# A change to a kernel

A Trainium2 kernel in Tile for eight cores. Each change is traced through the code before it is run; then its result is given, and at the end why.

## The inputs

From the reference program:

~~~python
D_MODEL = 1024
BATCH = 1
SEQ = 512
DEPTH = 2
RET_HEADS = 4
RET_QK_DIM = 128
RET_V_DIM = 256
MLSTM_HEADS = 4
MLSTM_QK_DIM = 128
MLSTM_V_DIM = 256
CONV_WIDTH = 4
CHUNK = 128
D_FF = -(-8 * D_MODEL // (3 * 256)) * 256
ROPE_BASE = 10000.0
NORM_EPS = 1e-5
DEEPNORM_ALPHA = (2 * DEPTH) ** 0.25
DEEPNORM_BETA = (8 * DEPTH) ** -0.25
RET_QK = RET_HEADS * RET_QK_DIM
RET_V = RET_HEADS * RET_V_DIM
ML_QK = MLSTM_HEADS * MLSTM_QK_DIM
ML_V = MLSTM_HEADS * MLSTM_V_DIM
IN_SIZES = (RET_QK, RET_QK, RET_V, RET_V, 2 * ML_QK, ML_V, ML_V, MLSTM_HEADS, MLSTM_HEADS, D_MODEL, D_MODEL)
IN_BETA = (1.0, 1.0, DEEPNORM_BETA, 1.0, 1.0, DEEPNORM_BETA, 1.0, 1.0, 1.0, 1.0, 1.0)
IN_OFFSETS = tuple(int(o) for o in np.cumsum(IN_SIZES)[:-1])
D_IN = int(sum(IN_SIZES))
kernel_name = "retnet_mlstm_gated_hybrid_deepnorm"
_drawn_inputs = setup_float32
def setup_float32(seed: int = 0) -> dict:
    key = jax.random.key(0)
    ks = jax.random.split(key, 20)
    f32 = jnp.float32
    def nrm(k, shape, scale):
        return jax.random.normal(k, shape, f32) * scale
    x = nrm(ks[0], (BATCH, SEQ, D_MODEL), 1.0)
    col_scale = jnp.concatenate([jnp.full((n,), c, f32) for n, c in zip(IN_SIZES, IN_BETA)])
    w_in = nrm(ks[1], (DEPTH, D_MODEL, D_IN), D_MODEL ** -0.5) * col_scale
    b_if = jnp.concatenate([
        nrm(ks[2], (DEPTH, MLSTM_HEADS), 0.1),
        jnp.linspace(3.0, 6.0, MLSTM_HEADS, dtype=f32)[None, :] + nrm(ks[3], (DEPTH, MLSTM_HEADS), 0.1)], axis=-1)
    b_merge = nrm(ks[4], (DEPTH, 2 * D_MODEL), 0.02)
    conv_w = nrm(ks[5], (DEPTH, CONV_WIDTH, 2 * ML_QK), CONV_WIDTH ** -0.5)
    conv_b = nrm(ks[6], (DEPTH, 2 * ML_QK), 0.02)
    ret_norm_g = 1.0 + nrm(ks[7], (DEPTH, RET_V), 0.02)
    mlstm_norm_g = 1.0 + nrm(ks[8], (DEPTH, ML_V), 0.02)
    w_proj_ret = nrm(ks[9], (DEPTH, RET_V, D_MODEL), RET_V ** -0.5 * DEEPNORM_BETA)
    w_proj_mlstm = nrm(ks[10], (DEPTH, ML_V, D_MODEL), ML_V ** -0.5 * DEEPNORM_BETA)
    w_out = nrm(ks[11], (DEPTH, D_MODEL, D_MODEL), D_MODEL ** -0.5 * DEEPNORM_BETA)
    ln1_g = 1.0 + nrm(ks[12], (DEPTH, D_MODEL), 0.02)
    ln1_b = nrm(ks[13], (DEPTH, D_MODEL), 0.02)
    w_gate_up = nrm(ks[14], (DEPTH, D_MODEL, 2 * D_FF), D_MODEL ** -0.5)
    w_down = nrm(ks[15], (DEPTH, D_FF, D_MODEL), D_FF ** -0.5 * DEEPNORM_BETA)
    ln2_g = 1.0 + nrm(ks[16], (DEPTH, D_MODEL), 0.02)
    ln2_b = nrm(ks[17], (DEPTH, D_MODEL), 0.02)
    return {"x": x, "w_in": w_in, "b_if": b_if, "b_merge": b_merge, "conv_w": conv_w, "conv_b": conv_b,
            "ret_norm_g": ret_norm_g, "mlstm_norm_g": mlstm_norm_g, "w_proj_ret": w_proj_ret,
            "w_proj_mlstm": w_proj_mlstm, "w_out": w_out, "ln1_g": ln1_g, "ln1_b": ln1_b,
            "w_gate_up": w_gate_up, "w_down": w_down, "ln2_g": ln2_g, "ln2_b": ln2_b}
def setup_float32(seed=0):
    import zlib
    import numpy as np
    out = dict(_drawn_inputs(seed))
    spreads = {}
    factors = {'b_merge': 8.0, 'conv_b': 8.0, 'ret_norm_g': 34.419, 'mlstm_norm_g': 35.781}
    for name, (base, spread) in spreads.items():
        noise = np.random.default_rng([zlib.crc32(name.encode()), seed]).standard_normal(out[name].shape)
        drawn = base * np.exp(spread * noise) if base else spread * noise
        out[name] = __import__('jax').numpy.asarray(drawn.astype(out[name].dtype))
    for name, factor in factors.items():
        out[name] = (out[name] * factor).astype(out[name].dtype)
    return out
def setup_inputs():
    return {k: jnp.asarray(v).astype(jnp.bfloat16) for k, v in setup_float32(0).items()}
~~~

## The kernel

This version passes the check below. Parts that the changes do not touch are left out, as marked.

~~~python
from contextlib import ExitStack
import numpy as np
import ml_dtypes
import concourse.bass as bass
from concourse import mybir
BF = mybir.dt.bfloat16
F32 = mybir.dt.float32
AF = mybir.ActivationFunctionType
ALU = mybir.AluOpType
ET = mybir.EngineType
AXES = ("core_a", "core_b", "hbm")
D, S, DEPTH, DFF = 1024, 512, 2, 2816
FS = DFF // 8
EPS = 1e-5
ALPHA = (2 * DEPTH) ** 0.25
KSCALE = 128 ** -0.5
NCH = 2
T = S // NCH
NB = T // 128
JW = (128, 128, FS - 256)
BIG = 1e15
LEAD = 8.0
FILL = 0.75
HC = (slice(0, 256, 2), slice(1, 256, 2), slice(256, FS))
LP_C, LP_B, LP_A = 0.11465077979863966, -3.562333080731679, 8.612738776612549
def input_shard_spec():
    col = (None, None, AXES)
    vec = (None, AXES)
    return {"w_proj_ret": col, "w_proj_mlstm": col, "w_out": col, "w_down": col,
            "ln1_g": vec, "ln1_b": vec, "ln2_g": vec, "ln2_b": vec}
# ... lines 31 to 47 left out
    per = np.zeros((8, 128, 16), np.float32)
# ... lines 49 to 61 left out
class Plan:
    LAT = {"PE": 0.2, "V": 0.13, "A": 0.17, "P": 0.13, "L": 0.9, "E": 0.0, "X": 0.35}
    def __init__(self):
        self.ops, self.lastw, self.readers = [], {}, {}
        self.bias = 0.0
    def op(self, eng, dur, fn, r=(), w=(), alloc=None, after=(), bias=0.0):
        i = len(self.ops)
        deps = set(after)
        for k in r:
            if k in self.lastw:
                deps.add(self.lastw[k])
        for k in w:
            if k in self.lastw:
                deps.add(self.lastw[k])
            deps.update(self.readers.get(k, ()))
        deps.discard(i)
        self.ops.append(dict(eng=eng, dur=dur, fn=fn, deps=deps, alloc=alloc, keys=set(r) | set(w), bias=bias + self.bias))
        for k in r:
            self.readers.setdefault(k, set()).add(i)
        for k in w:
            self.lastw[k] = i
            self.readers[k] = set()
        return i
    def lat(self, a, b):
        ea, eb = self.ops[a]["eng"], self.ops[b]["eng"]
        if ea == eb == "PE":
            return 0.0
        if ea == eb and ea in ("V", "A", "P"):
            return 0.07
        return self.LAT[ea]
# ... lines 92 to 116 left out
        def pe_run(st, work):
            t = st
            while work > 1e-9:
                q = int(t // tick)
                warm1, warm2 = ticks.get(q - 1, 0.0) >= 1.28, ticks.get(q - 2, 0.0) >= 1.28
                slow = (16 / 13 if warm2 else 1.0) if warm1 else 2.0
                d = min(work * slow, (q + 1) * tick - t)
                ticks[q] = ticks.get(q, 0.0) + d / slow
                work -= d / slow
                t += d + 1e-9
            return t
# ... lines 128 to 201 left out
def kernel(tc, ins, outs):
# ... lines 203 to 209 left out
    vec, act, pool_e = nc.vector, nc.scalar, nc.gpsimd
    stt, tts, ttt = vec.scalar_tensor_tensor, vec.tensor_scalar, vec.tensor_tensor
    last_pe = [None]
    def mm(*a, **k):
        last_pe[0] = nc.tensor.matmul(*a, **k)
    def tp(*a):
        last_pe[0] = nc.tensor.transpose(*a)
    with ExitStack() as stack, tc.sbuf_pool(name="sb", bufs=1) as sb, tc.psum_pool(name="ps", bufs=1) as psp, \
            tc.manual_schedule(engines={ET.PE, ET.DVE, ET.Activation, ET.Pool, ET.SP}):
        tiles = {}
        def tl(name, shape, dt=F32):
            if name not in tiles:
                tiles[name] = sb.tile(list(shape), dt, name=name)
            return tiles[name]
# ... lines 224 to 226 left out
        per, vrows, lrows, grows = tl("per", [128, 16]), tl("vrows", [24, 128], BF), tl("lrows", [8, 128], BF), tl("grows", [4, 256], BF)
        m_ml, m_rt, lg = per[:, 0:1], per[:, 1:2], per[:, 2:3]
# ... lines 229 to 262 left out
        for l in range(DEPTH):
            w.append({k: tl(f"w{k}{l}", sh, BF) for k, sh in {
                "if": [128, 8, 8], "qk": [128, 2, 8, 128], "vg": [128, 8, 2, 256], "gab": [128, 2, 8, 128],
                "pr": [128, 4, 2, 128], "pm": [128, 4, 2, 128], "out": [128, 8, 128], "gu": [128, 2, 8, FS],
                "d0": [128, 8, 2, 128], "d2": [128, 8, 128]}.items()})
        loads = []
        for l in range(DEPTH):
            wi = ins["w_in"][l].rearrange("(kt p) c -> p kt c", p=128)
            wg = ins["w_gate_up"][l].rearrange("(kt p) c -> p kt c", p=128)
            wd = ins["w_down"][l].rearrange("(r x) c -> r x c", r=8)
            wl = w[l]
            d = {"if": (wl["if"][:], wi[:, :, 6144:6152], .45)}
            for s in range(2):
                d[f"qk{s}"] = (wl["qk"][:, s], wi[:, :, bass.ds(kind * 3072 + head * 128 + 512 * s, 128)], 1.46)
                d[f"vg{s}"] = (wl["vg"][:, :, s, :], wi[:, :, bass.ds(kind * 3072 + head * 256 + 1024 * (1 + s), 256)], 1.57)
                d[f"gab{s}"] = (wl["gab"][:, s], wi[:, :, bass.ds(pid * 128 + 6152 + 1024 * s, 128)], 1.46)
                for k in range(2):
                    d[f"gu{s}{k}"] = (wl["gu"][:, s, 4 * k:4 * k + 4, :], wg[:, 4 * k:4 * k + 4, bass.ds(pid * FS + DFF * s, FS)], 1.07)
            d["pr"] = (wl["pr"][:], ins["w_proj_ret"][l].rearrange("(r p i) c -> p r i c", p=128, i=2), .77)
            d["pm"] = (wl["pm"][:], ins["w_proj_mlstm"][l].rearrange("(r p i) c -> p r i c", p=128, i=2), .77)
            d["out"] = (wl["out"][:], ins["w_out"][l].rearrange("(kt p) c -> p kt c", p=128), 1.46)
            d["d0"] = (wl["d0"][:], wd[:, 0:256, :].rearrange("r (p i) c -> p r i c", i=2), 1.6)
            d["d2"] = (wl["d2"][0:96], wd[:, 256:FS, :].rearrange("r p c -> p r c"), 1.1)
            loads.append(d)
        idf, tri, cmask = cf[:, 0:128], cf[:, 128:256], cf[:, 256:384]
        P = Plan()
        op = P.op
        psn = {}
        def E(t, k):
            op("E", t, None, w=[k])
        eta = {"qk0": 4.3, "if": 5.2, "qk1": 6.9, "cf": 7.5, "vg0": 9.3, "vg1": 10.9, "x2": 11.7, "x3": 12.5, "gab0": 14, "gab1": 15.5,
               "pr": 17, "pm": 17.8, "out": 19.2, "gu00": 20.3, "gu10": 21.4, "gu01": 22.5, "gu11": 23.6, "d0": 25.2, "d2": 26.3}
        for k in ("qk0", "if", "qk1", "cf", "vg0", "vg1", "x2", "x3", "gab0", "gab1", "pr", "pm", "out", "gu00", "gu10", "gu01", "gu11", "d0", "d2"):
# ... lines 296 to 298 left out
            elif k[0] == "x":
                b = int(k[1])
                nc.sync.dma_start(out=xrow[b], in_=ins["x"][0, b * 128:(b + 1) * 128, :])
                E(eta[k] + 1.0, k)
            else:
                nc.sync.dma_start(out=loads[0][k][0], in_=loads[0][k][1])
                E(eta[k] + 1.0, f"w{k}0")
        E(2.7, "x0")
        E(3.7, "x1")
        for i, nm in enumerate(("ln1_g", "ln1_b", "ln2_g", "ln2_b")):
            nc.sync.dma_start(out=lrows[2 * i:2 * i + 2, :], in_=ins[nm][:, :])
        E(3.0, "cb"), E(4.6, "per"), E(3.7, "bif"), E(7.8, "vrows"), E(13.0, "grows"), E(7.5, "rot"), E(15.5, "xown"), E(28.0, "lrows")
        banks = {"b": [f"b{i}" for i in range(5)], "s": [f"s{i}" for i in range(3)], "t": [f"t{i}" for i in range(4)]}
        bt = {}
        for n in banks["b"]:
            bt[n] = psp.tile([128, 512], F32, name="ps_" + n)
        sbank = psp.tile([128, 512], F32, name="ps_s")
# ... lines 316 to 318 left out
        for q in range(2):
            tbank = psp.tile([128, 1024], BF, name=f"ps_t{q}")
            for h in range(2):
                bt[f"t{2 * h + q}"] = tbank[:, h * 512:(h + 1) * 512]
        def ps(k):
            return bt[P.bank_of["ps:" + k]]
        def pa(kind, k):
            return dict(alloc=(kind, "ps:" + k), w=["ps:" + k])
        ones_b, ones_f, zrow = tl("ones_b", [128, T], BF), tl("ones_f", [128, 128]), tl("zrow", [128, T])
        qkraw, qkf, vt = tl("qkraw", [128, 2, 3 + S], BF), tl("qkf", [128, 2, S], BF), tl("vt", [128, 4, 257], BF)
        op("V", .3, lambda: (vec.memset(ones_b[:], 1.0), vec.memset(ones_f[:], 1.0)), w=["ones"])
        op("V", .3, lambda: (vec.memset(qkraw[:, :, 0:3], 0.0), vec.memset(vt[:, :, 256:257], 1.0), vec.memset(zrow[:], 0.0)), w=["zero"])
        op("A", 1.3, lambda: act.activation(tl("tbl", [1, 8])[:], ones_f[0:1, 0:8], AF.Exp), r=["ones"])
        def warm(k, n):
            def f():
                for _ in range(n):
                    mm(ps(f"warm{k}")[:, 0:T], ones_b[:, 0:128], ones_b[:], start=True, stop=True)
            op("PE", .107 * n, f, r=["ones"], **pa("b", f"warm{k}"))
        warm(0, 16)
        x0_t = w[DEPTH - 1]["vg"][:].rearrange("p k s e -> p (k s e)")
        xT = [[x0_t[:, c * 8 * T:(c + 1) * 8 * T].rearrange("p (k t) -> p k t", k=8) for c in range(NCH)]]
        for l in range(1, DEPTH):
            xT.append([rx[c]["x1"][:] for c in range(NCH)])
        def xtrans(b):
            c, nb = divmod(b, NB)
            for hf in range(2):
                k = f"xt{b}{hf}"
                def f(hf=hf, k=k):
                    for q in range(4):
                        kt = hf * 4 + q
                        tp(ps(k)[:, q * 128:(q + 1) * 128], xrow[b][:, kt * 128:(kt + 1) * 128], idb)
                op("PE", .22, f, r=["cb", f"x{b}"], **pa("t", k))
                dst = xT[0][c][:, hf * 4:hf * 4 + 4, nb * 128:nb * 128 + 128]
                if hf == 0:
                    op("V", .33, lambda dst=dst, k=k: vec.tensor_copy(dst, ps(k)[:].rearrange("p (k t) -> p k t", k=4)), r=["ps:" + k], w=[f"r:x1{c}/{nb}{hf}"])
                else:
                    op("A", .48, lambda dst=dst, k=k: act.copy(dst, ps(k)[:].rearrange("p (k t) -> p k t", k=4)), r=["ps:" + k], w=[f"r:x1{c}/{nb}{hf}"])
        vcl, vc, ng, tmpg, bmh, cwm = tl("vcl", [128, 8]), tl("vc", [128, 24]), tl("ng", [128, DEPTH, 2]), tl("tmpg", [128, 2, 4]), tl("bmh", [128, 4]), tl("cwm", [128, 20])
        cd = tl("cd", [128, DEPTH, 5, 2, 128], BF)
        agb = tl("agb", [128, DEPTH, 4, 128])
        bifc, bifb, bifm, wis, wim = tl("bifc", [128, DEPTH, 2]), tl("bifb", [128, DEPTH, 2], BF), tl("bifm", [128, DEPTH, 2, 4]), tl("wis", [128, DEPTH, 8, 2], BF), tl("wim", [128, 8, 2, 4])
        oneh = per[:, 3:11].rearrange("p (a b) -> p a b", a=2)
        def setup_if(l):
            op("V", .15, lambda: (ttt(out=bifm[:, l], in0=bif[:, l, :].rearrange("p (a b) -> p a b", a=2), in1=oneh, op=ALU.mult),
                                  vec.reduce_sum(bifc[:, l], bifm[:, l], axis=mybir.AxisListType.X),
                                  vec.tensor_copy(bifb[:, l], bifc[:, l])), r=["bif", "per"], w=[f"bifb{l}"])
            op("V", .4, lambda: (ttt(out=wim[:], in0=w[l]["if"][:].rearrange("p k (a b) -> p k a b", a=2), in1=oneh.unsqueeze(1).to_broadcast([128, 8, 2, 4]), op=ALU.mult),
                                 vec.reduce_sum(tl("wisf", [128, 8, 2])[:], wim[:], axis=mybir.AxisListType.X),
                                 vec.tensor_copy(wis[:, l], tl("wisf", [128, 8, 2])[:])), r=["wif%d" % l, "per"], w=[f"wis{l}", "wim"])
        def setup_vc():
            def f():
                tp(ps("vc")[:, 0:24], vrows[0:24, :], idb[0:24, 0:24])
            op("PE", .05, f, r=["cb", "vrows"], **pa("t", "vc"))
            def fg():
                for h in range(2):
                    tp(ps("vg")[:, 4 * h:4 + 4 * h], grows[:, h:256:2], idb[0:4, 0:4])
            op("PE", .1, fg, r=["cb", "grows"], **pa("t", "vg"))
            def g():
                vec.tensor_copy(vc[:], ps("vc")[:, 0:24])
                tts(out=cwm[:], in0=vc[:, 4:24], scalar1=per[:, 14:15], scalar2=None, op0=ALU.mult)
            op("V", .3, g, r=["ps:vc", "per"], w=["vc", "cwm"])
            def g2():
                vch = ps("vg")[:, 0:8].rearrange("p (h a) -> p h a", h=2)
                tts(out=tmpg[:, :, 0:2], in0=vch[:, :, 0:2], scalar1=m_rt, scalar2=0.5, op0=ALU.mult, op1=ALU.mult)
                tts(out=tmpg[:, :, 2:4], in0=vch[:, :, 2:4], scalar1=m_ml, scalar2=0.5, op0=ALU.mult, op1=ALU.mult)
                ttt(out=ng[:].rearrange("p l h -> p h l"), in0=tmpg[:, :, 0:2], in1=tmpg[:, :, 2:4], op=ALU.add)
                tts(out=bmh[:], in0=vc[:, 0:4], scalar1=0.5, scalar2=None, op0=ALU.mult)
            op("V", .7, g2, r=["vc", "per", "ps:vg"], w=["ng", "bmh"])
        def setup_vcl():
            op("PE", .05, lambda: tp(ps("vcl")[:, 0:8], lrows[:, :], idb[0:8, 0:8]), r=["cb", "lrows"], **pa("t", "vcl"))
            op("V", .12, lambda: vec.tensor_copy(vcl[:], ps("vcl")[:, 0:8]), r=["ps:vcl"], w=["vcl"])
        def setup_cd(l):
            cw4 = cwm[:, l * 8:l * 8 + 8].rearrange("p (j s) -> p j s", j=4)
            idx = idb.unsqueeze(1).unsqueeze(1)
            if l == 0:
                for s in range(2):
                    op("V", .75, lambda s=s: ttt(out=cd[:, l, 0:4, s], in0=idb.unsqueeze(1).to_broadcast([128, 4, 128]),
                                                 in1=cw4[:, :, s:s + 1].to_broadcast([128, 4, 128]), op=ALU.mult), r=["cwm", "cb"], w=[f"cd{l}"])
                op("V", .4, lambda: ttt(out=cd[:, l, 4], in0=idb.unsqueeze(1).to_broadcast([128, 2, 128]),
                                        in1=cwm[:, 16 + 2 * l:18 + 2 * l].unsqueeze(2).to_broadcast([128, 2, 128]), op=ALU.mult), r=["cwm", "cb"], w=[f"cd{l}"])
            else:
                for s in range(2):
                    op("P", 1.2, lambda s=s: pool_e.tensor_tensor(out=cd[:, l, 0:4, s], in0=idb.unsqueeze(1).to_broadcast([128, 4, 128]),
                                                                  in1=cw4[:, :, s:s + 1].to_broadcast([128, 4, 128]), op=ALU.mult), r=["cwm", "cb"], w=[f"cd{l}"])
                op("P", .7, lambda: pool_e.tensor_tensor(out=cd[:, l, 4], in0=idb.unsqueeze(1).to_broadcast([128, 2, 128]),
                                                         in1=cwm[:, 16 + 2 * l:18 + 2 * l].unsqueeze(2).to_broadcast([128, 2, 128]), op=ALU.mult), r=["cwm", "cb"], w=[f"cd{l}"])
        def setup_agb(l):
            k = f"agb{l}"
            def f():
                for q in range(4):
                    mm(ps(k)[:, q * 128:(q + 1) * 128], idb[0:8, 2 * q + l:2 * q + l + 1].to_broadcast([8, 128]), lrows[:, :], start=True, stop=True)
            op("PE", .45, f, r=["cb", "lrows"], **pa("b", k))
            sc = 1.0 if l == DEPTH - 1 else ALPHA
            def g():
                act.mul(agb[:, l, 0:2, :], ps(k)[:, 0:256].rearrange("p (k c) -> p k c", k=2), ALPHA)
                act.mul(agb[:, l, 2:4, :], ps(k)[:, 256:512].rearrange("p (k c) -> p k c", k=2), sc)
            op("A", .55, g, r=["ps:" + k], w=[k])
        ax = [tl(f"ax{c}", [128, NB, 128]) for c in range(NCH)]
        def setup_ax(c):
            op("P", .5, lambda: pool_e.tensor_scalar(out=ax[c][:], in0=xown[:, c * NB:(c + 1) * NB, :], scalar1=ALPHA, scalar2=0.0, op0=ALU.mult, op1=ALU.add),
               r=["xown"], w=[f"ax{c}"])
        used = [0]
        def gather(dst, src, cols, r, w_, bias=0.0):
            def f():
                sem = cc.sems[used[0]]
                used[0] += 1
                inc = cc.remote_dma_broadcast_einops(dst, src, remote_sem=sem, repeat="R p f -> S p R f")
                cc.wait_inc(sem, inc, acquire=[dst])
            return op("X", max(.13, cols * .0057), f, r=r, w=w_, bias=bias)
        G, lf, Mb = tl("G", [128, 4]), tl("lf", [128, 4]), [tl(f"Mb{c}", [128, T]) for c in range(NCH)]
        hist = {}
        def xkeys(c):
            return [f"r:x1{c}"] + [f"r:x1{c}/{nb}{hf}" for nb in range(NB) for hf in range(2)]
        def gate_chain(l, c):
            x, b0 = xT[l][c], c * NB
# ... lines 434 to 437 left out
            def f():
                for nb in range(NB):
                    for kt in range(8):
                        mm(ps(k)[:, nb * 2:nb * 2 + 2], x[:, kt, nb * 128:(nb + 1) * 128], wis[:, l, kt, :], start=(kt == 0), stop=False)
                    mm(ps(k)[:, nb * 2:nb * 2 + 2], ones_b[0:1, 0:128], bifb[0:1, l, :], start=False, stop=True)
            op("PE", .55, f, r=xkeys(c) + [f"wis{l}", f"bifb{l}", "ones"], **pa("s", k))
            fp = lambda: pv()[:, :, 1]
            n = lambda s: f"{s}{c}"
            op("V", .13, lambda: (vec.tensor_copy(tl(f"iff{c}", [128, NB, 2])[:], pv())), r=["ps:" + k], w=[n("iff")])
            iff = tl(f"iff{c}", [128, NB, 2])
            fi = iff[:, :, 1]
            op("V", .08, lambda: stt(out=fa[:], in0=fi, scalar=-1.0, in1=fi, op0=ALU.mult, op1=ALU.min), r=[n("iff")], w=[n("fa")])
            op("A", .1, lambda: act.activation(te[:], fa[:], AF.Exp), r=[n("fa")], w=[n("te")])
            op("V", .08, lambda: stt(out=q[:], in0=te[:], scalar=LP_B, in1=te[:], op0=ALU.add, op1=ALU.mult), r=[n("te")], w=[n("q")])
            op("V", .08, lambda: stt(out=y[:], in0=q[:], scalar=LP_A, in1=te[:], op0=ALU.add, op1=ALU.mult), r=[n("q"), n("te")], w=[n("y")])
            op("A", .1, lambda: act.activation(e1[:], y[:], AF.Exp, scale=-LP_C), r=[n("y")], w=[n("e1")])
            op("V", .3, lambda: (tts(out=hh[:], in0=fi, scalar1=0.0, scalar2=1.0, op0=ALU.min, op1=ALU.add),
                                 tts(out=hh[:], in0=hh[:], scalar1=m_ml, scalar2=lg, op0=ALU.mult, op1=ALU.add),
                                 stt(out=hh[:], in0=y[:], scalar=per[:, 13:14], in1=hh[:], op0=ALU.mult, op1=ALU.add),
                                 tts(out=u[:], in0=te[:], scalar1=1.0, scalar2=per[:, 12:13], op0=ALU.add, op1=ALU.mult)),
               r=[n("iff"), n("y"), n("te"), "per"], w=[n("hh"), n("u")])
            op("V", .2, lambda: (ttt(out=ls[:], in0=u[:], in1=e1[:], op=ALU.mult),
                                 ttt(out=lf[:, b0:b0 + NB], in0=ls[:], in1=hh[:], op=ALU.add)),
               r=[n("u"), n("e1"), n("hh")], w=[n("ls"), n("lf")])
            kf = f"cs{l}{c}"
            lsum = tl("lsum", [128, 1])
            if c == 0:
                op("V", .08, lambda: ttt(out=lsum[:], in0=lf[:, 0:1], in1=lf[:, 1:2], op=ALU.add), r=[n("lf")], w=["lsum"])
            def cs():
                p = ps(kf)
                mm(p[:, 0:NB], tri, lf[:, b0:b0 + NB], start=True, stop=False)
                if c:
                    mm(p[:, 0:NB], ones_f[:], lsum[:].to_broadcast([128, NB]), start=False, stop=False)
                mm(p[:, 1:2], ones_f[:], lf[:, b0:b0 + 1], start=False, stop=True)
            op("PE", .3 + .15 * c, cs, r=["cf", "ones", n("lf")] + ["lsum"] * c, **pa("s", kf))
            op("V", .12, lambda: ttt(out=G[:, b0:b0 + NB], in0=iff[:, :, 0], in1=ps(kf)[:, 0:NB], op=ALU.subtract), r=["ps:" + kf, n("iff")], w=[n("G")])
            fs = sm("fs")
            kg = f"pg{l}{c}"
            def rowb():
                for nb in range(NB):
                    mm(ps(kg)[:, nb * 128:(nb + 1) * 128], G[:, b0 + nb:b0 + nb + 1].to_broadcast([128, 128]), idf, start=True, stop=True)
            op("PE", .46, rowb, r=[n("G"), "cf"], **pa("b", kg))
            op("V", .08, lambda: vec.tensor_copy(fs[:], ps(kf)[:, 0:NB]), r=["ps:" + kf], w=[n("fs")])
            init = 0.0 if c == 0 else Mb[c - 1][:, T - 1:T]
            op("V", .62, lambda: vec.tensor_tensor_scan(out=Mb[c][:], data0=ps(kg)[:, 0:T], data1=zrow[:], initial=init, op0=ALU.max, op1=ALU.max),
               r=["ps:" + kg, "zero"] + [f"Mb{d}" for d in range(c)], w=[f"Mb{c}"])
            for nb in range(NB):
                m = b0 + nb
                ar = tl(f"ar{nb}", [128, 128])
                op("V", .27, lambda nb=nb, m=m, ar=ar: stt(out=ar[:], in0=Mb[c][:, nb * 128:(nb + 1) * 128], scalar=G[:, m:m + 1], in1=cmask, op0=ALU.subtract, op1=ALU.max),
                   r=[f"Mb{c}", n("G"), "cf"], w=[f"ar{nb}"])
                op("A", .2, lambda nb=nb, m=m, ar=ar: act.activation(tl(f"dt{c}{m}", [128, T], BF)[:, nb * 128:(nb + 1) * 128], ar[:], AF.Exp, scale=-1.0),
                   r=[f"ar{nb}"], w=[f"dt{c}{m}d"])
            for m in range(b0 + NB):
                lo = max((m - b0 + 1) * 128, 0)
                if lo < T:
                    op("A", .25 if lo else .35, lambda m=m, lo=lo: act.activation(tl(f"dt{c}{m}", [128, T], BF)[:, lo:T], Mb[c][:, lo:T], AF.Exp, bias=G[:, m:m + 1], scale=-1.0),
                       r=[f"Mb{c}"] + [f"G{d}" for d in range(c + 1)], w=[f"dt{c}{m}o"])
            em, fm, mc = sm("em"), sm("fm"), sm("mc")
            for nb in range(NB):
                op("V", .27, lambda nb=nb: stt(out=tl("mj", [128, 128])[:], in0=Mb[c][:, nb * 128:(nb + 1) * 128], scalar=1.0, in1=idf, op0=ALU.mult, op1=ALU.mult, accum_out=mc[:, nb:nb + 1]),
                   r=[f"Mb{c}", "cf"], w=[n("mc") + str(nb)])
            op("V", .1, lambda: ttt(out=fm[:], in0=mc[:], in1=fs[:], op=ALU.add), r=[n("mc") + "0", n("mc") + "1", n("fs")], w=[n("fm")])
            op("A", .1, lambda: act.activation(em[:], fm[:], AF.Exp, scale=-1.0), r=[n("fm")], w=[n("em0")])
            op("V", .08, lambda: tts(out=em[:], in0=em[:], scalar1=BIG, scalar2=None, op0=ALU.min), r=[n("em0")], w=[n("em")])
        def qk_chain(l, c):
            x, t0 = xT[l][c], c * T
            k = f"qk{l}{c}"
            for s in range(2):
                def f(s=s):
                    for kt in range(8):
                        mm(ps(k)[:, s * T:(s + 1) * T], w[l]["qk"][:, s, kt, :], x[:, kt, :], start=(kt == 0), stop=(kt == 7))
                a = pa("b", k) if s == 0 else dict(w=["ps:" + k])
                op("PE", .87, f, r=xkeys(c) + [f"wqk{s}{l}"], **a)
            raw = qkraw[:, :, 3 + t0:3 + t0 + T]
            r3 = lambda kk: ps(kk)[:, 0:2 * T].rearrange("p (s t) -> p s t", s=2)
            op("A", .47, lambda: act.copy(raw, r3(k)), r=["ps:" + k, "zero"], w=[f"raw{c}"])
            bc = lambda i: rot[:, i, t0:t0 + T].unsqueeze(1).to_broadcast([128, 2, T])
            ra, rb, th, si = (tl(f"{n}{c}", [128, 2, T], BF) for n in ("ra", "rb", "thq", "siq"))
            op("P", 1.1, lambda: pool_e.tensor_tensor(out=ra[:], in0=raw, in1=bc(0), op=ALU.mult), r=[f"raw{c}", "rot"], w=[f"ra{c}"])
            kw, kc = f"sw{l}{c}", f"cv{l}{c}"
            def sw():
                for s in range(2):
                    mm(ps(kw)[:, s * T:(s + 1) * T], perm, qkraw[:, s, 3 + t0:3 + t0 + T], start=True, stop=True)
            op("PE", .23, sw, r=["cb", f"raw{c}"], **pa("b", kw))
            def cv():
                for s in range(2):
                    for j in range(4):
                        mm(ps(kc)[:, s * T:(s + 1) * T], cd[:, l, j, s, :], qkraw[:, s, t0 + j:t0 + j + T], start=(j == 0), stop=False)
                    mm(ps(kc)[:, s * T:(s + 1) * T], cd[:, l, 4, s, :], ones_b[:], start=False, stop=True)
            op("PE", 1.09, cv, r=[f"cd{l}", "ones"] + [f"raw{d}" for d in range(c + 1)], **pa("b", kc))
            op("V", .6, lambda: ttt(out=rb[:], in0=r3(kw), in1=bc(1), op=ALU.mult), r=["ps:" + kw, "rot"], w=[f"rb{c}"])
            op("V", .34, lambda: ttt(out=ra[:], in0=ra[:], in1=rb[:], op=ALU.add), r=[f"rb{c}"], w=[f"ra{c}"])
            op("A", .47, lambda: act.activation(th[:], r3(kc), AF.Tanh), r=["ps:" + kc], w=[f"thq{c}"])
            op("V", .6, lambda: stt(out=si[:], in0=th[:], scalar=1.0, in1=r3(kc), op0=ALU.add, op1=ALU.mult), r=["ps:" + kc, f"thq{c}"], w=[f"siq{c}"])
            op("V", .34, lambda: ttt(out=qkf[:, :, t0:t0 + T], in0=si[:], in1=ra[:], op=ALU.add), r=[f"siq{c}", f"ra{c}"], w=[f"qkf{c}"])
        def vg_block(l, c, nb):
            x, b = xT[l][c], c * NB + nb
            k = f"vg{l}{b}"
            def f():
                for kt in range(8):
                    mm(ps(k)[:], x[:, kt, nb * 128:(nb + 1) * 128], w[l]["vg"][:, kt].rearrange("p s e -> p (s e)"), start=(kt == 0), stop=(kt == 7))
            op("PE", 1.73, f, r=[f"r:x1{c}", f"r:x1{c}/{nb}0", f"r:x1{c}/{nb}1", f"wvg0{l}", f"wvg1{l}"], **pa("b", k))
            vm, vj = tl(f"vm{b}", [128, 1]), tl("vj", [128, 256], BF)
            op("A", .35, lambda: act.activation(vj[:], ps(k)[:, 0:256], AF.Copy, scale=-1.0 / 256, accum_out=vm[:]), r=["ps:" + k], w=[f"vm{b}"])
            op("V", .35, lambda: tts(out=vt[:, b, 0:256], in0=ps(k)[:, 0:256], scalar1=vm[:], scalar2=None, op0=ALU.add), r=["ps:" + k, f"vm{b}", "zero"], w=[f"vt{b}"])
            th, gw, gt = tl(f"th{nb}", [128, 256], BF), tl(f"gw{nb}", [128, 256], BF), tl(f"gt{b}", [128, 256], BF)
            op("A", .27, lambda: act.activation(th[:], ps(k)[:, 256:512], AF.Tanh, scale=0.5), r=["ps:" + k], w=[f"th{nb}"])
            op("A", .4, lambda: act.activation(gw[:], ps(k)[:, 256:512], AF.Identity, scale=m_rt, bias=m_ml), r=["ps:" + k, "per"], w=[f"gw{nb}"])
            op("V", .34, lambda: stt(out=gt[:], in0=th[:], scalar=1.0, in1=gw[:], op0=ALU.add, op1=ALU.mult), r=[f"th{nb}", f"gw{nb}"], w=[f"gt{b}"])
        def scores(l, c):
            t0, b0 = c * T, c * NB
            for m in range(b0 + NB):
                lo = max(m * 128, t0) - t0
                k = f"sc{l}{c}{m}"
                op("PE", .12, lambda m=m, lo=lo, k=k: mm(ps(k)[:, lo:T], qkf[:, 1, m * 128:(m + 1) * 128], qkf[:, 0, t0 + lo:t0 + T], start=True, stop=True),
                   r=[f"qkf{d}" for d in range(c + 1)], **pa("b", k))
                op("V", .34 if lo == 0 else .21, lambda m=m, lo=lo, k=k: stt(out=tl(f"pt{c}{m}", [128, T], BF)[:, lo:T], in0=ps(k)[:, lo:T], scalar=KSCALE, in1=tl(f"dt{c}{m}", [128, T], BF)[:, lo:T], op0=ALU.mult, op1=ALU.mult),
                   r=["ps:" + k, f"dt{c}{m}d", f"dt{c}{m}o"], w=[f"pt{c}{m}"])
        def heads_out(l, c, nb):
            b = c * NB + nb
            k = f"nu{l}{b}"
            def f():
                for m in range(b + 1):
                    mm(ps(k)[:, 0:257], tl(f"pt{c}{m}", [128, T], BF)[:, nb * 128:(nb + 1) * 128], vt[:, m, :], start=(m == 0), stop=(m == b))
            op("PE", .13 * (b + 1), f, r=[f"pt{c}{m}" for m in range(b + 1)] + [f"vt{m}" for m in range(b + 1)], **pa("b", k))
            sq, ssq, d1, rs = tl("vj", [128, 256], BF), tl(f"ssq{b}", [128, 1]), tl(f"d1{b}", [128, 1]), tl(f"rs{b}", [128, 1])
            em = tl(f"em{c}", [128, NB])
            op("A", .35, lambda: act.activation(sq[:], ps(k)[:, 0:256], AF.Square, accum_out=ssq[:]), r=["ps:" + k], w=[f"ssq{b}"])
            def den():
                stt(out=d1[:], in0=ps(k)[:, 256:257], scalar=m_ml, in1=em[:, nb:nb + 1], op0=ALU.mult, op1=ALU.max)
                stt(out=d1[:], in0=ps(k)[:, 256:257], scalar=per[:, 12:13], in1=d1[:], op0=ALU.mult, op1=ALU.max)
                stt(out=d1[:], in0=d1[:], scalar=EPS, in1=d1[:], op0=ALU.mult, op1=ALU.mult)
            op("V", .45, den, r=["ps:" + k, f"em{c}", "per"], w=[f"d1{b}"])
            op("V", .08, lambda: stt(out=d1[:], in0=ssq[:], scalar=1.0 / 256, in1=d1[:], op0=ALU.mult, op1=ALU.add), r=[f"ssq{b}"], w=[f"d1{b}"])
            op("P", .55, lambda: pool_e.tensor_tensor(out=rs[:], in0=d1[:], in1=per[:, 11:12], op=ALU.pow), r=[f"d1{b}", "per"], w=[f"rsh{b}"])
            ob, os_ = tl(f"ob{b}", [128, 256], BF), tl(f"os{b}", [128, 256], BF)
            op("V", .4, lambda: stt(out=ob[:], in0=ps(k)[:, 0:256], scalar=rs[:], in1=tl(f"gt{b}", [128, 256], BF)[:], op0=ALU.mult, op1=ALU.mult),
               r=["ps:" + k, f"rsh{b}", f"gt{b}"], w=[f"ob{b}"])
            kt_ = f"ot{l}{b}"
            def g():
                for h in range(2):
                    tp(ps(kt_)[:, h * 128:(h + 1) * 128], ob[:, h:256:2], idb)
            op("PE", .15, g, r=[f"ob{b}", "cb"], **pa("t", kt_))
            op("A", .25, lambda: act.mul(os_[:, 0:128], ps(kt_)[:, 0:128], ng[:, l, 0:1]), r=["ps:" + kt_, "ng"], w=[f"os{b}0"])
            op("V", .2, lambda: tts(out=os_[:, 128:256], in0=ps(kt_)[:, 128:256], scalar1=ng[:, l, 1:2], scalar2=None, op0=ALU.mult), r=["ps:" + kt_, "ng"], w=[f"os{b}1"])
            gather(rx[c]["o"][:, nb], os_[:], 256, [f"os{b}0", f"os{b}1"], [f"r:o{b}"])
        def gates(l, c):
            x = xT[l][c]
            k = f"ga{l}{c}"
            ga = tl(f"ga{c}", [128, 2, T], BF)
            for s in range(2):
                def f(s=s):
                    for kt in range(8):
                        mm(ps(k)[:, s * T:(s + 1) * T], w[l]["gab"][:, s, kt, :], x[:, kt, :], start=(kt == 0), stop=(kt == 7))
                a = pa("b", k) if s == 0 else dict(w=["ps:" + k])
                op("PE", .87, f, r=xkeys(c) + [f"wgab{s}{l}"], **a)
            for s in range(2):
                op("A", .37, lambda s=s: act.activation(ga[:, s, :], ps(k)[:, s * T:(s + 1) * T], AF.Tanh, scale=0.5, bias=bmh[:, 2 * l + s:2 * l + s + 1]),
                   r=["ps:" + k, "bmh"], w=[f"ga{c}{s}"])
        def proj(l, c):
            ro = rx[c]["o"]
            ga, ya, ms = tl(f"ga{c}", [128, 2, T], BF), tl(f"ya{c}", [128, 2, T], BF), tl(f"ms{c}", [128, T], BF)
            for s, wn in enumerate(("pr", "pm")):
                k = f"py{l}{c}{s}"
                def f(s=s, wn=wn, k=k):
                    for kt in range(8):
                        mm(ps(k)[:, 0:T], w[l][wn][:, kt // 2, kt % 2, :], ro[:, :, s * 4 + kt // 2, (kt % 2) * 128:(kt % 2 + 1) * 128], start=(kt == 0), stop=(kt == 7))
                op("PE", .87, f, r=[f"r:o{c * NB + nb}" for nb in range(NB)] + [f"w{wn}{l}"], **pa("b", k))
                op("V", .34, lambda s=s, k=k: stt(out=ya[:, s], in0=ga[:, s], scalar=1.0, in1=ps(k)[:, 0:T], op0=ALU.add, op1=ALU.mult), r=["ps:" + k, f"ga{c}{s}"], w=[f"ya{c}{s}"])
            op("V", .2, lambda: ttt(out=ms[:], in0=ya[:, 0], in1=ya[:, 1], op=ALU.add), r=[f"ya{c}0", f"ya{c}1"], w=[f"ms{c}"])
            gather(rx[c]["m"][:], ms[:], T, [f"ms{c}"], [f"r:m{c}"])
        def mix(l, c):
            rm, k = rx[c]["m"], f"z0{l}{c}"
            def f():
                for nb in range(NB):
                    for kt in range(8):
                        mm(ps(k)[:, nb * 128:(nb + 1) * 128], rm[:, kt, nb * 128:(nb + 1) * 128], w[l]["out"][:, kt, :], start=(kt == 0), stop=(kt == 7))
            op("PE", .92, f, r=[f"r:m{c}", f"wout{l}"], **pa("b", k))
        def lnorm(l, c, i):
            k = f"z{i}{l}{c}"
            z, zst, mv, rst = tl(f"z{c}", [128, NB, 128]), tl(f"zst{c}{i}", [128, NB, 6]), tl(f"zmv{c}{i}", [128, NB, 2]), tl(f"zrs{c}{i}", [128, NB])
            N = lambda s: f"{s}{c}{i}"
            op("V", .34, lambda: stt(out=z[:], in0=ps(k)[:, 0:T].rearrange("p (n d) -> p n d", n=NB), scalar=0.5, in1=ax[c][:], op0=ALU.mult, op1=ALU.add),
               r=["ps:" + k, f"ax{c}"], w=[f"z{c}"])
            for nb in range(NB):
                op("V", .2, lambda nb=nb: vec.bn_stats(zst[:, nb, :], z[:, nb, :]), r=[f"z{c}"], w=[N("zst") + str(nb)])
            gather(rx[c][f"s{i}"][:], zst[:].rearrange("p n s -> p (n s)"), 12 * NB // 2, [N("zst") + str(nb) for nb in range(NB)], [f"r:s{i}{c}"])
            rs_ = rx[c][f"s{i}"]
            for nb in range(NB):
                op("V", .12, lambda nb=nb: vec.bn_aggr(mv[:, nb, :], rs_[:, :, nb * 6:(nb + 1) * 6]), r=[f"r:s{i}{c}"], w=[N("mv") + str(nb)])
            def pw():
                ve = tl(f"zve{c}{i}", [128, NB])
                tts(out=ve[:], in0=mv[:, :, 1], scalar1=EPS, scalar2=None, op0=ALU.add)
            op("V", .08, pw, r=[N("mv") + "0", N("mv") + "1"], w=[N("ve")])
            op("P", .66, lambda: pool_e.tensor_tensor(out=rst[:], in0=tl(f"zve{c}{i}", [128, NB])[:], in1=per[:, 11:12].to_broadcast([128, NB]), op=ALU.pow), r=[N("ve"), "per"], w=[N("rst")])
            if l == DEPTH - 1 and i == 1:
                yo = tl(f"yo{c}", [128, NB, 128], BF)
                rf = rx[c]["x1"][:].rearrange("p r t -> p (r t)").rearrange("p (n r d) -> p n r d", n=NB, r=8)
                for nb in range(NB):
                    op("V", .22, lambda nb=nb: stt(out=z[:, nb, :], in0=z[:, nb, :], scalar=mv[:, nb, 0:1], in1=agb[:, l, 2 * i, :], op0=ALU.subtract, op1=ALU.mult),
                       r=[N("mv") + str(nb), f"z{c}", f"agb{l}"], w=[N("zf") + str(nb)])
                for nb in range(NB):
                    op("V", .22, lambda nb=nb: stt(out=yo[:, nb, :], in0=z[:, nb, :], scalar=rst[:, nb:nb + 1], in1=agb[:, l, 2 * i + 1, :], op0=ALU.mult, op1=ALU.add),
                       r=[N("rst"), N("zf") + str(nb), f"agb{l}"], w=[f"yo{c}{nb}"])
                    gather(rf[:, nb], yo[:, nb, :], 128, [f"yo{c}{nb}"], [f"r:y{c}{nb}"] + xkeys(c))
                for nb in range(NB):
                    r0 = c * T + nb * 128
                    op("L", .77, lambda nb=nb, r0=r0: nc.sync.dma_start(out=out[0, r0:r0 + 128, :], in_=rf[:, nb].rearrange("p r d -> p (r d)")), r=[f"r:y{c}{nb}"])
                return
            xn, xs = tl(f"xn{c}", [128, NB, 128], BF), tl(f"xs{c}", [128, T], BF)
            kx = f"xn{i}{l}{c}"
            ig = 4 * i + l
            for nb in range(NB):
                op("V", .26, lambda nb=nb: tts(out=xn[:, nb, :], in0=z[:, nb, :], scalar1=mv[:, nb, 0:1], scalar2=rst[:, nb:nb + 1], op0=ALU.subtract, op1=ALU.mult),
                   r=[f"z{c}", N("mv") + str(nb), N("rst")], w=[f"xn{c}{nb}"])
                a = pa("t", kx) if nb == 0 else dict(w=["ps:" + kx])
                op("PE", .1, lambda nb=nb: tp(ps(kx)[:, nb * 128:(nb + 1) * 128], xn[:, nb, :], idb), r=[f"xn{c}{nb}", "cb"], **a)
            op("A", .3, lambda: act.activation(xs[:, 0:128], ps(kx)[:, 0:128], AF.Identity, scale=vcl[:, ig:ig + 1], bias=vcl[:, ig + 2:ig + 3]), r=["ps:" + kx, "vcl"], w=[f"xs{c}0"])
            op("V", .25, lambda: tts(out=xs[:, 128:T], in0=ps(kx)[:, 128:T], scalar1=vcl[:, ig:ig + 1], scalar2=vcl[:, ig + 2:ig + 3], op0=ALU.mult, op1=ALU.add), r=["ps:" + kx, "vcl"], w=[f"xs{c}1"])
            gather(rx[c][f"x{i}"][:], xs[:], T, [f"xs{c}0", f"xs{c}1"], xkeys(c) if i else [f"r:m{c}"])
            ab = lambda q: agb[:, l, 2 * i + q, :].unsqueeze(1).to_broadcast([128, NB, 128])
            op("P", .65, lambda: pool_e.tensor_tensor(out=ax[c][:], in0=xn[:], in1=ab(0), op=ALU.mult), r=[f"xn{c}0", f"xn{c}1", f"agb{l}"], w=[f"ax{c}"])
            op("P", .65, lambda: pool_e.tensor_tensor(out=ax[c][:], in0=ax[c][:], in1=ab(1), op=ALU.add), r=[f"agb{l}"], w=[f"ax{c}"])
        def up(l, c, j):
            x, jw, k = rx[c]["x0"], JW[j], f"up{l}{c}{j}"
            ids = []
            for s in range(2):
                def f(s=s):
                    for kt in range(8):
                        mm(ps(k)[0:jw, s * T:(s + 1) * T], w[l]["gu"][:, s, kt, HC[j]], x[:, kt, :], start=(kt == 0), stop=(kt == 7))
                a = pa("b", k) if s == 0 else dict(w=["ps:" + k])
                ids.append(op("PE", .87, f, r=[f"r:m{c}", f"wgu{s}0{l}", f"wgu{s}1{l}"], **a))
            th, sg, hs = tl(f"thg{j}", [128, T], BF), tl(f"sg{j}", [128, T]), tl(f"hs{c}{j}", [128, T], BF)
            op("A", .28, lambda: act.activation(th[0:jw, :], ps(k)[0:jw, 0:T], AF.Tanh, scale=0.5), r=["ps:" + k], w=[f"thg{j}"])
            op("V", .34, lambda: stt(out=sg[0:jw, :], in0=th[0:jw, :], scalar=1.0, in1=ps(k)[0:jw, 0:T], op0=ALU.add, op1=ALU.mult), r=["ps:" + k, f"thg{j}"], w=[f"sg{j}"])
            op("V", .34, lambda: ttt(out=hs[0:jw, :], in0=sg[0:jw, :], in1=ps(k)[0:jw, T:2 * T], op=ALU.mult), r=["ps:" + k, f"sg{j}"], w=[f"hs{c}{j}"])
            gather(rx[c][f"h{j}"][0:jw], hs[0:jw, :], T * (jw / 128), [f"hs{c}{j}"], [f"r:h{j}{c}"])
            return ids[0]
        def down(l, c):
            k = f"z1{l}{c}"
            for j in range(3):
                def f(j=j):
                    for nb in range(NB):
                        for r in range(8):
                            mm(ps(k)[:, nb * 128:(nb + 1) * 128], rx[c][f"h{j}"][0:JW[j], r, nb * 128:(nb + 1) * 128],
                               (w[l]["d0"][:, r, j, :] if j < 2 else w[l]["d2"][0:96, r, :]), start=(j == 0 and r == 0 and nb == 0), stop=(j == 2 and r == 7 and nb == NB - 1))
                a = pa("b", k) if j == 0 else dict(w=["ps:" + k])
                op("PE", .9, f, r=[f"r:h{j}{c}", f"wd0{l}", f"wd2{l}"], **a)
        def load(l, names, after):
            for k in names:
                def f(k=k):
                    i = nc.sync.dma_start(out=loads[l][k][0], in_=loads[l][k][1])
                    tc.add_manual_dep(i.ins, last_pe[0].ins.name, mybir.DependencyInfo(mybir.DependencyClass.Sync, mybir.DependencyReason.DATA), reason="spread weight loads")
                op("L", loads[l][k][2], f, w=[f"w{k}{l}"], after=[after])
# ... lines 693 to 705 left out
        for l in range(DEPTH):
            nx = l + 1 < DEPTH
            for c in range(NCH):
                P.bias = LEAD if c == 0 else 0.0
                gate_chain(l, c)
                qk_chain(l, c)
# ... lines 712 to 717 left out
            for c in range(NCH):
                P.bias = LEAD if c == 0 else 0.0
                proj(l, c)
                mix(l, c)
# ... lines 722 to 733 left out
        for i in order:
            if i < 0:
                for _ in range(-i):
                    mm(fill, ones_b[:, 0:128], ones_b[:, 0:128], start=True, stop=True)
            elif P.ops[i]["fn"]:
                P.ops[i]["fn"]()
~~~

## The check

Each version is built for the chip and then run in the instruction-level simulator with its race detector on. The run must end, and the outputs must be finite and agree with the reference within bounds. A version can fail by a data race, a semaphore race, a deadlock, NaN or inf, wrong values, a read of memory that it has not written, or a refusal by the build. The simulator fills memory that was never written with NaN and refuses most reads of bytes that still belong to an earlier tile. Tile gives a tile its slot at its first write; tiles of one tag take their slots in the order in which the code first writes them, while other ready work may be reordered; a deadlock over slots is found when the kernel is built.

## Change 1, to the kernel above

~~~diff
--- before.py
+++ after.py
@@ -534,16 +534,18 @@
         def vg_block(l, c, nb):
             x, b = xT[l][c], c * NB + nb
             k = f"vg{l}{b}"
-            def f():
-                for kt in range(8):
-                    mm(ps(k)[:], x[:, kt, nb * 128:(nb + 1) * 128], w[l]["vg"][:, kt].rearrange("p s e -> p (s e)"), start=(kt == 0), stop=(kt == 7))
-            op("PE", 1.73, f, r=[f"r:x1{c}", f"r:x1{c}/{nb}0", f"r:x1{c}/{nb}1", f"wvg0{l}", f"wvg1{l}"], **pa("b", k))
+            for s in range(2):
+                def f(s=s):
+                    for kt in range(8):
+                        mm(ps(k)[:, s * 256:(s + 1) * 256], x[:, kt, nb * 128:(nb + 1) * 128], w[l]["vg"][:, kt, s], start=(kt == 0), stop=(kt == 7))
+                a = pa("b", k) if s == 0 else dict(w=["pg:" + k])
+                op("PE", .87, f, r=[f"r:x1{c}", f"r:x1{c}/{nb}0", f"r:x1{c}/{nb}1", f"wvg{s}{l}"] + (["ps:" + k] if s else []), **a)
             vm, vj = tl(f"vm{b}", [128, 1]), tl("vj", [128, 256], BF)
             op("A", .35, lambda: act.activation(vj[:], ps(k)[:, 0:256], AF.Copy, scale=-1.0 / 256, accum_out=vm[:]), r=["ps:" + k], w=[f"vm{b}"])
-            op("V", .35, lambda: tts(out=vt[:, b, 0:256], in0=ps(k)[:, 0:256], scalar1=vm[:], scalar2=None, op0=ALU.add), r=["ps:" + k, f"vm{b}", "zero"], w=[f"vt{b}"])
+            op("A", .37, lambda: act.activation(vt[:, b, 0:256], ps(k)[:, 0:256], AF.Identity, bias=vm[:]), r=["ps:" + k, f"vm{b}", "zero"], w=[f"vt{b}"])
             th, gw, gt = tl(f"th{nb}", [128, 256], BF), tl(f"gw{nb}", [128, 256], BF), tl(f"gt{b}", [128, 256], BF)
-            op("A", .27, lambda: act.activation(th[:], ps(k)[:, 256:512], AF.Tanh, scale=0.5), r=["ps:" + k], w=[f"th{nb}"])
-            op("A", .4, lambda: act.activation(gw[:], ps(k)[:, 256:512], AF.Identity, scale=m_rt, bias=m_ml), r=["ps:" + k, "per"], w=[f"gw{nb}"])
+            op("A", .27, lambda: act.activation(th[:], ps(k)[:, 256:512], AF.Tanh, scale=0.5), r=["pg:" + k, "ps:" + k], w=[f"th{nb}"])
+            op("A", .4, lambda: act.activation(gw[:], ps(k)[:, 256:512], AF.Identity, scale=m_rt, bias=m_ml), r=["pg:" + k, "ps:" + k, "per"], w=[f"gw{nb}"])
             op("V", .34, lambda: stt(out=gt[:], in0=th[:], scalar=1.0, in1=gw[:], op0=ALU.add, op1=ALU.mult), r=[f"th{nb}", f"gw{nb}"], w=[f"gt{b}"])
         def scores(l, c):
             t0, b0 = c * T, c * NB
@@ -626,11 +628,7 @@
             rs_ = rx[c][f"s{i}"]
             for nb in range(NB):
                 op("V", .12, lambda nb=nb: vec.bn_aggr(mv[:, nb, :], rs_[:, :, nb * 6:(nb + 1) * 6]), r=[f"r:s{i}{c}"], w=[N("mv") + str(nb)])
-            def pw():
-                ve = tl(f"zve{c}{i}", [128, NB])
-                tts(out=ve[:], in0=mv[:, :, 1], scalar1=EPS, scalar2=None, op0=ALU.add)
-            op("V", .08, pw, r=[N("mv") + "0", N("mv") + "1"], w=[N("ve")])
-            op("P", .66, lambda: pool_e.tensor_tensor(out=rst[:], in0=tl(f"zve{c}{i}", [128, NB])[:], in1=per[:, 11:12].to_broadcast([128, NB]), op=ALU.pow), r=[N("ve"), "per"], w=[N("rst")])
+            op("P", .7, lambda: pool_e.scalar_tensor_tensor(out=rst[:], in0=mv[:, :, 1], scalar=EPS, in1=per[:, 11:12].to_broadcast([128, NB]), op0=ALU.add, op1=ALU.pow), r=[N("mv") + "0", N("mv") + "1", "per"], w=[N("rst")])
             if l == DEPTH - 1 and i == 1:
                 yo = tl(f"yo{c}", [128, NB, 128], BF)
                 rf = rx[c]["x1"][:].rearrange("p r t -> p (r t)").rearrange("p (n r d) -> p n r d", n=NB, r=8)
~~~

### Trace

1. The diff, in order.
 - vg_block matmul: one 8-step group over 512 columns of bank `ps:vg{l}{b}` becomes two groups, columns 0:256 and 256:512. The second writes key `pg:` and reads `ps:`.
 - Weight operand: `w[l]["vg"][:, kt, s]`, with key `wvg{s}{l}`.
 - `vt` centring: moves from vector `tts` add to ScalarE `Identity` with `bias=vm[:]`.
 - `th` and `gw`: now read `pg:` as well as `ps:`.
 - lnorm: vector add of EPS into `zve` plus Pool pow become one Pool `scalar_tensor_tensor`, reading `mv` and `per[:, 11:12]`, writing `rst`.

2. Shapes of the new matmuls. `"vg": [128, 8, 2, 256]`, so `[:, kt, s]` is [128, 256] at element offset kt*512 + s*256. For kt=0,s=0 that is 0..255; for kt=3,s=1, 1792..2047; for kt=7,s=1, 3840..4095, the end. The old rearranged operand joined s and e, so its columns 0:256 were s=0 and 256:512 were s=1. The output slices match. `f(s=s)` binds s early, and `k`, `x` and `nb` are arguments or locals of one call. The arithmetic is the same product per column.

3. Does the second group's start damage the first? Each bank holds 512 fp32. Group s=0 runs kt=0 (start) to kt=7 (stop). Group s=1 then starts in the same bank and clears written-bits over it. The Trainium skill's PSUM page says only bits are cleared, not data, and that harm comes when another group still has an accumulating matmul to issue. Here s=0 has none: each closure emits all eight matmuls at once, and the s=1 op carries `ps:` + k as a read, so the planner places it after the s=0 op, whose `pa` writes that key. Columns 0:256 keep finished sums and 256:512 are overwritten at kt=0, then accumulated. Sound.

4. Could ScalarE read columns 0:256 while TensorE writes 256:512? The `vj` op reads only `ps:`, so the planner may emit it before or after s=1, with no plan edge between them. The quadrants and bank are the same, a collision if they overlapped. The hand plan is not the synchronisation, though: the ops run under Tile, which serialises any two engines on one bank of one tensor, and each "b" bank is its own `psp.tile([128, 512], F32)`. If `vj` is emitted first, the s=1 matmuls wait for it; if s=1 is emitted first, `vj` waits. Overlap is excluded in both orders. There may be a stall, but no cycle, because every wait points to an earlier-emitted instruction.

5. Is the bank given away early? `bank_of` maps "ps:" keys and `op` records `keys=set(r)|set(w)`. Every user of the bank carries "ps:" + k: s=0 writes it; s=1 reads it; `vj`, `vt`, `th` and `gw` read it. The release code lies in the part of schedule left out, but no consumer of the bank lacks the allocation key, including `th` and `gw`, which keep `ps:` beside `pg:`. `pg:` is unique per l and b and has no allocation of its own; s=1 writes it before `th` and `gw` read it. No bank is reached through a name not allocated.

6. Weight keys. For layer 0, `E(eta[k] + 1.0, f"w{k}0")` gives `wvg00` and `wvg10`, matching `wvg{s}{l}`. For layer 1, `load` writes `wvg01` and `wvg11`. Each half now depends only on the half it reads. Real DMA order comes from Tile's tracking of the tile bytes, provided the load is emitted first, and the key forces that for each s.

7. Layer-1 "vg" memory also holds layer 0's `xT`: `x0_t = w[DEPTH - 1]["vg"]`. May the layer-1 load now be emitted before the s=1 matmuls of layer 0 read it? The `after` choice is in left-out lines. Both halves feed `ob`: s=0 through `vt` and `nu`, s=1 through `gt`. Any load gated on an op downstream of a block's heads_out stays behind both halves of that block, as it stayed behind the single op. vg_block returned no id before and returns none now, so no captured id shifts meaning. Printed lines show no new opening.

8. The centring on ScalarE. `vm` is the fp32 accumulator of Copy scaled by -1/256, hence minus the mean. `Identity` with bias gives in + vm, the value the vector add gave, written as bf16 to SBUF. PSUM in, SBUF out and a [128, 1] bias are legal there. Producer and consumer are now on one engine. The Trainium skill's VectorE page warns that a ScalarE accumulator used by the next ScalarE op can be stale with no semaphore. Tile tracks the `vm` read-after-write and emits the wait, and the plan orders them through `vm{b}`. The `zero` read orders the memset of column 256, which this write, 0:256, does not touch. Layer 1's rewrite of `vt{b}` waits for layer 0's heads_out readers by key and by Tile.

9. Among the waits that left with the vector `vt` add: its read of `ps:` and its edge on `vm`. Both are on the replacement. heads_out still reads `vt{m}`. `vj` is also the junk output of the Square; its same-engine reuse is unchanged.

10. Pool instruction. `mv` is [128, NB=2, 2], so `mv[:, :, 1]` is [128, 2] with step 2; in1 is [128, 1] broadcast to [128, 2]; out is [128, 2]. All are SBUF fp32, so GpSimd's lack of a PSUM port is not at issue. Formula: (var + EPS) pow per11, the same as the two former ops, with the operand order preserved: scalar op first, then in1 as exponent. Only the order of engines changes.

11. Do `mv` writers precede? `bn_aggr` for nb=0 and nb=1 write keys mv0 and mv1, and the new op reads both plus `per`. Tile supplies the cross-engine semaphore from the real bytes. Later writes of `mv` (layer 1, same c,i) are behind the Pool read by key. `rst` consumers still use `N("rst")`. Key `N("ve")` and tile `zve` have no other printed user.

12. Is the op accepted on Pool? The kernel already runs pow on Pool in `tensor_tensor`, and add with immediates in Pool `tensor_scalar`. The Trainium skill does not say that `scalar_tensor_tensor` is unavailable on GpSimd, nor that it is available; the listed quadrant refusal needs SBUF start partitions that differ, and here all start at 0. This stays an open risk of build refusal, not a demonstrated fault.

13. Weighing. The values are unchanged, the half-bank access is serialised by Tile, and the bank's lifetime key is on every user. The riskiest new access is the `vj` read of columns 0:256 beside the s=1 writes of the same bank; Tile's same-bank ordering closes it. What remains is the unconfirmed Pool form. The forecast is a pass, with build refusal as the main alternative.

Verdict before the run: it passes the check (chance of passing: 75 in 100).

### Result

The version was refused by the build.

~~~text
ValueError: I-867: Engine Pool is invalid for TensorScalarPtr instruction. Must be DVE. A scalar_tensor_tensor runs only on the Vector engine (DVE), and the compiler refuses the program. Use nc.vector.scalar_tensor_tensor
~~~

## Trying a fix

Step 12 of the trace named this risk and left it open: whether Pool accepts a scalar_tensor_tensor. The message I-867 settles it: the form, built as a TensorScalarPtr instruction, must be on DVE. The lnorm line with pool_e.scalar_tensor_tensor is the only Pool use printed. The EPS add needs an accepted form before the Pool pow.

~~~diff
--- before.py
+++ after.py
@@ -629,5 +629,9 @@
             for nb in range(NB):
                 op("V", .12, lambda nb=nb: vec.bn_aggr(mv[:, nb, :], rs_[:, :, nb * 6:(nb + 1) * 6]), r=[f"r:s{i}{c}"], w=[N("mv") + str(nb)])
-            op("P", .7, lambda: pool_e.scalar_tensor_tensor(out=rst[:], in0=mv[:, :, 1], scalar=EPS, in1=per[:, 11:12].to_broadcast([128, NB]), op0=ALU.add, op1=ALU.pow), r=[N("mv") + "0", N("mv") + "1", "per"], w=[N("rst")])
+            def pw():
+                ve = tl(f"zve{c}{i}", [128, NB])
+                pool_e.tensor_scalar(out=ve[:], in0=mv[:, :, 1], scalar1=EPS, scalar2=0.0, op0=ALU.add, op1=ALU.add)
+                pool_e.tensor_tensor(out=rst[:], in0=ve[:], in1=per[:, 11:12].to_broadcast([128, NB]), op=ALU.pow)
+            op("P", .8, pw, r=[N("mv") + "0", N("mv") + "1", "per"], w=[N("rst")])
             if l == DEPTH - 1 and i == 1:
                 yo = tl(f"yo{c}", [128, NB, 128], BF)
~~~

Both Pool calls use kinds that the passing kernel already builds: tensor_scalar with two immediates, and the tensor_tensor pow. The EPS add stays off the Vector engine, as the change intended, and Tile orders the two calls through ve. The tile is the small one the kernel had before. New risks are the add-add pair on Pool and a shifted plan order; the split vg_block groups and the ScalarE centring may hide a second fault. Chance of passing: 80 in 100.

The patched version passed the check.

The run confirms that the build takes both Pool calls and, though not on a chip, that the `vg_block` split and ScalarE centring pass beside them; neither was tested alone. The patch cures the fault, keeps the EPS add on Pool and gives up the single instruction. "the only Pool use printed" is true of `scalar_tensor_tensor` alone: `setup_ax`, `setup_cd` and others use Pool in other forms.

## Why change 1 failed

The rule comes from the build's message: a `scalar_tensor_tensor` is for the Vector engine. The engine decides it, not shapes, memory or ALU operations. Before the change, every printed use went through `stt`, bound to `vec`, and Pool was given `tensor_tensor` and `tensor_scalar` in the printed lines. The lnorm line stands ahead of the early return, so no planner order avoids it.

On a chip. The build refuses this version, so no program exists and nothing reaches a chip.

The trace in hindsight. Step 12 asked the right question, "Is the op accepted on Pool?", and supported it with other instructions: pow in a Pool `tensor_tensor`, add in a Pool `tensor_scalar`. That shows that the ALU operations are accepted there, not the instruction form. The printed code held a hint, not proof: every other printed `scalar_tensor_tensor` goes through `stt`, and the EPS add ahead of the Pool pow was a separate vector `tts`. The builder's engine rule itself was known only to someone who knows the checker.

Step 13's forecast of a pass was wrong, though it named build refusal as the main alternative, which is what happened. Steps 3, 4 and 8 on `vg_block` hold: the patched version passed and keeps those lines.

Step 10's shapes and formula are right but did not bear on the refusal. Its closing line, "Only the order of engines changes", is wrong: the add moves from the Vector engine to Pool, and two instructions become one of another form, which the build refuses. The patched version also has the add on Pool, as an instruction of its own, and passes, so the move was not the fault; the fused form was.

To carry over. When a change gives Pool an instruction form that it did not run before, by fusing instructions or by moving one from another engine, check that the builder allows that form on Pool; the same ALU operation in a Pool `tensor_tensor` does not show it, and a `scalar_tensor_tensor` is for the Vector engine only.
